# A change to a kernel

A Trainium2 kernel in raw Bass. Each change is traced through the code before it is run; then its result is given, and at the end why.

## The inputs

From the reference program:

~~~python
D_MODEL = 1024
BATCH = 1
SEQ = 256
DEPTH = 2
MLA_HEADS = 16
MLA_Q_RANK = 384
MLA_KV_RANK = 256
MLA_NOPE = 64
MLA_ROPE = 32
MLA_QK = MLA_NOPE + MLA_ROPE
MLA_V = 64
ROPE_THETA = 10000.0
Q_BLOCK = 128
GLA_HEADS = 4
GLA_DK = D_MODEL // 2 // GLA_HEADS
GLA_DV = D_MODEL // GLA_HEADS
GLA_GATE_RANK = 16
GLA_TAU = 16.0
GLA_CHUNK = 64
PEER_HEADS = 8
PEER_NKEYS = 128
PEER_EXPERTS = PEER_NKEYS * PEER_NKEYS
PEER_QDIM = 128
PEER_HALF = PEER_QDIM // 2
PEER_TOPK = 16
PEER_BLOCK = 128
NORM_EPS = 1e-6
N_MLA = (DEPTH + 1) // 2
N_GLA = DEPTH // 2
DEPTH_2 = 1
CHUNK = 64
D_CONV = 1024
CONV_WIDTH = 3
HEAD_DIM = 64
N_HEADS = 16
D_ATT = N_HEADS * HEAD_DIM
N_GROUPS = 4
EXPERTS_PER_GROUP = 8
N_EXPERTS = N_GROUPS * EXPERTS_PER_GROUP
TOP_K = 2
D_EXPERT = 512
MOE_BLOCK = 256
EPS = 1e-6
SPLITS = (D_CONV, D_CONV, D_CONV, D_ATT, D_ATT, D_ATT, N_HEADS, D_MODEL, D_MODEL)
D_IN_PROJ = sum(SPLITS)
_drawn_inputs = setup_inputs
def setup_inputs(seed=0):
    out = dict(first_inputs(seed))
    for name, value in second_inputs(seed + 1).items():
        if name != "x":
            out[name + "_2"] = value
    return out
def setup_inputs(seed=0):
    import zlib
    import numpy as np
    out = dict(_drawn_inputs(seed))
    spreads = {}
    factors = {'gla_b_g': 3.02, 'conv_b_2': 4.092, 'norm_final_g_2': 2.881}
    for name, (base, spread) in spreads.items():
        noise = np.random.default_rng([zlib.crc32(name.encode()), seed]).standard_normal(out[name].shape)
        drawn = base * np.exp(spread * noise) if base else spread * noise
        out[name] = __import__('jax').numpy.asarray(drawn.astype(out[name].dtype))
    for name, factor in factors.items():
        out[name] = (out[name] * factor).astype(out[name].dtype)
    return out
~~~

## The kernel

This version passes the check below. Parts that the changes do not touch are left out, as marked.

~~~python
import numpy as np
import concourse.bass as bass
from concourse import mybir
from contextlib import ExitStack
P = 128
S, D = 256, 1024
NT = S // P
KD = D // P
BANK = 512
EPS = 1e-6
NEG = -1e30
QR, KVR, ROPE, NOPE, DV = 384, 256, 32, 64, 64
H, QK = 16, NOPE + ROPE
HALF = ROPE // 2
GH, GDK, GDV, GR, CH = 4, 128, 256, 16, 64
# ... lines 16 to 20 left out
FH, FD = 16, 64
NG, EPG, NE, F = 4, 8, 32, 512
SLOTS = 32
ROUNDS = S // SLOTS
GANG = P // SLOTS
QUADS = NE // GANG
PLACES = 8
NW, PIECE = 5, 2048
RU, RV = 9, 9
# ... lines 30 to 37 left out
STAGES = BEFORE + [key for beside in BESIDE for key in beside] + AFTER
BETWEEN = [{-1: "v10", 0: "v11", 1: "gc0", 2: "gc1", 3: "gc2", 4: "gc3", 5: "ga0", 6: "ga1"},
           {-1: "ga2", 0: "ga3", 1: "yc0", 2: "yc1", 3: "oT0_0", 4: "oT0_1"}]
def attention_jobs(t, between={}):
# ... lines 42 to 44 left out
    for g in range(H // 2):
        jobs.append(f"T{t}_{g}")
        if g + 2 < H // 2:
            jobs.append(f"S{t}_{g + 2}")
        jobs += other(g) + [f"O{t}_{g}"]
# ... lines 50 to 52 left out
def stage_jobs(stage, v):
# ... lines 54 to 65 left out
    if stage == "mix":
# ... lines 67 to 72 left out
def attention_order(t):
    return [f"m{t}_{g}" for g in range(H // 2)]
def stage_steps(kind, stage, v):
    if kind == "dve":
        if stage == "mla":
            return ["xn", "cos_arg", "lat", "qn", "kn"] + attention_order(v) + [f"n{v}", "resid"]
        if stage == "route":
            return ["xn", "shift", "ready"]
        if stage == "gla":
            return ["xn", "abs", "b", "qd", "kd", "at", "state1", "on", "state2", "resid"]
        if stage == "mixa":
            return ["xn0"]
# ... lines 85 to 91 stand in the diff
        return ["exp"]
    if stage == "gla":
        return ["exp", "ln", "eb", "ekd"]
    if stage == "mixa":
        return []
    if stage == "mix":
        return ["exp", "ln"] + [f"e{t}_{g}" for t in range(2) for g in range(H // 2)] + ["sig"]
# ... lines 99 to 101 left out
    for key in STAGES:
# ... lines 103 to 106 left out
JOB = number(stage_jobs)
STEP = {kind: number(lambda s, v, kind=kind: stage_steps(kind, s, v)) for kind in ("dve", "act")}
def stage_rows(stage, v):
    if stage == "mla":
        return {"x1": 2, "down0": 4, "down1": 3, "cq": 2, "q0": 1, "q1": 1, "q2": 6, "kv0": 1, "kv1": 1, "kv2": 1,
                "kv3": 5, "qT1": 1, "qT3": 1, "kT1": 1,
                **{f"{m}{v}_{g}": 1 for g in range(H // 2) for m in "TO"}, "out0": 3, "out1": 4}
# ... lines 114 to 122 left out
def row_targets():
    out, n = [0] * len(JOB), 0
    for g, beside in enumerate(BESIDE):
        n = g * P + LAG + 1 if g else 0
        for key in beside:
            more = stage_rows(*key)
            for name in stage_jobs(*key):
                n += more.get(name, 0)
                out[JOB[key + (name,)] - 1] = n
# ... lines 132 to 145 left out
        at = ROW_TARGET[job - 2]
# ... lines 147 to 181 left out
PIECES = [(key, half) for key in STAGES for piece in stage_pieces(*key) for half in halves(*piece)]
def build(nc, a, out):
# ... lines 184 to 187 left out
    with ctx:
        def sb(name, shape, dt=f32):
            return ctx.enter_context(nc.sbuf_tensor(name, shape, dt))
        def sem(name):
            return ctx.enter_context(nc.semaphore(name))
# ... lines 193 to 197 left out
        before = sb("before", [P, P])
# ... lines 199 to 212 left out
        small = sb("small", [P, 256])
        rows = sb("rows", [P, (RU + RV) * D + NW * PIECE])
        ring = rows[:, (RU + RV) * D:].rearrange("p (s n) -> p s n", s=NW)
# ... lines 216 to 218 left out
        work = sb("work", [P, 8960])
# ... lines 220 to 227 left out
        def carve(region, at, *shape):
            n = int(np.prod(shape))
            v = region[:, at:at + n]
            if len(shape) == 2:
                v = v.rearrange("p (a b) -> p a b", a=shape[0])
            if len(shape) == 3:
                v = v.rearrange("p (a b c) -> p a b c", a=shape[0], b=shape[1])
            return v
        xn = carve(work, 0, D)
# ... lines 237 to 241 left out
        m_S = carve(work, 3360, 2, BANK)
        m_pT = carve(work, 4384, 2, BANK)
        m_o, m_oT = carve(work, 0, D), carve(work, 5408, H // 2, P)
# ... lines 245 to 249 left out
        k_V = carve(kept, 4096, NT, D)
# ... lines 251 to 263 left out
        g_v, g_r = carve(work, 3072, D), carve(work, 4096, D)
        g_z, g_e = carve(work, 5120, GH, P), carve(work, 5632, GH, P)
        g_o = carve(work, 5120, D)
        g_b, g_kd = carve(work, 6144, GH, P), carve(work, 6656, GH, P)
        g_kv = [carve(work, 0, D), carve(work, 6144, D)]
# ... lines 269 to 274 left out
        x_xT = carve(work, 0, KD, S)
        x_z = carve(work, 2048, KD, S + 2)
        x_q, x_k = carve(work, 4112, KD, S), carve(work, 6160, KD, S)
        x_v = carve(rows, 8192, NT, D)
        x_oT = carve(rows, 10240, KD, S)
        x_cum, x_f = diag[:, 2:4, :].rearrange("p a b -> p (a b)"), carve(kept, 3072, S)
        x_cc, x_cb = carve(rows, 0, KD, S), carve(rows, 2048, KD, S)
        x_cu = carve(rows, 4096, KD, S)
        x_gc, x_ga = x_cu, carve(kept, 0, KD, S)
        x_S, x_pT = (px[:, i, :].rearrange("p (a b) -> p a b", a=2) for i in range(2))
        x_bias = [carve(rows, 6144, H, P), carve(rows, 12288, H, S)]
# ... lines 286 to 291 stand in the diff
        e_P = carve(work, 5120, NT, P)
        e_Pw = carve(work, 5376, NT, P)
        e_PwT = carve(work, 5632, NT, P)
        e_silu = carve(kept, 4096, F)
        e_gain = px[:, 0, :]
        e_router = px[:, 1, 0:KD * (NG + NE)].rearrange("p (k n) -> p k n", k=KD)
        e_act = carve(work, 6144, F)
        e_actT = carve(kept, 4608, F // P, P)
        e_y = carve(work, 6656, D)
        e_lg = carve(work, 7680, NT, NG + NE)
        e_pg = carve(work, 7760, NT, 8)
        e_pe = carve(work, 7776, NT, EPG)
        e_oh = carve(work, 7792, NT, 8)
        e_A, e_W = carve(work, 7808, NT, NE), carve(work, 7872, NT, NE)
        e_rank = carve(work, 7936, 3, NE)
        e_iota = carve(work, 5888, S)
        e_top = carve(work, 8288, 2, 8)
        e_tmp = carve(work, 8304, 4, NE)
# ... lines 310 to 315 stand in the diff
        fin_gain = carve(kept, 5120, D)
        const_ready = sem("const_ready")
        loaded = sem("loaded")
        h_here = [sem(f"h_here{t}") for t in range(NT)]
        pos_here = sem("pos_here")
        weights = [sem(f"weights{i}") for i in range(NW)]
        filled = sem("filled")
        emptied = sem("emptied")
        dve_step = sem("dve_step")
        act_step = sem("act_step")
        dve_link = sem("dve_link")
        act_link = sem("act_link")
        u_here = [sem(f"u_here{i}") for i in range(RU)]
        v_here = [sem(f"v_here{i}") for i in range(RV)]
        u_used = sem("u_used")
        v_used = sem("v_used")
        gelu_ready = sem("gelu_ready")
        wgt_ready = sem("wgt_ready")
        diag_ready = sem("diag_ready")
# ... lines 335 to 340 stand in the diff
        e_X_read = sem("e_X_read")
        e_gu_filled = sem("e_gu_filled")
        e_silu_ready = sem("e_silu_ready")
        e_act_ready = sem("e_act_ready")
        e_turned = sem("e_turned")
        e_turned_read = sem("e_turned_read")
        e_y_filled = sem("e_y_filled")
        e_y_read = sem("e_y_read")
        e_added = sem("e_added")
        e_iota_ready = sem("e_iota_ready")
        fin_ready = sem("fin_ready")
        stored = sem("stored")
# ... lines 353 to 357 left out
        def job_bank(key, name):
            return psum[:, (JOB[key + (name,)] - 1) % NB, :]
        def piece_source(what, c0, n, k0, kn):
            if what[:-1].endswith("_gain"):
                return a[what.split("_")[0] + "_norm_g"][int(what[-1]):int(what[-1]) + 1, :].to_broadcast([P, D])
            if what == "mix_gain":
                return a["norm_mix_g_2"].to_broadcast([P, D])
            w = {"w_down": a["mla_w_down"], "w_uq": a["mla_w_uq"], "w_ukv": a["mla_w_ukv"], "mla_w_o": a["mla_w_o"],
                 "gla_w_in": a["gla_w_in"], "gla_w_o": a["gla_w_o"], "w_in_2": a["w_in_2"],
                 "w_conv_out": a["w_conv_out_2"], "w_att_out": a["w_att_out_2"], "w_out": a["w_out_2"]}.get(what)
            if w is None:
                w = a["peer_w_query"][int(what[-1])]
            return w[k0 * P:(k0 + kn) * P, c0:c0 + n].rearrange("(k p) n -> p k n", p=P)
# ... lines 371 to 378 stand in the diff
        def e_matrix(odd, m, e):
            at = 3 * GANG * odd + GANG * m + e
            return e_place(at).rearrange("p (k n) -> p k n", k=F // P if m == 2 else KD)
        def e_here(eng, r, i, odd, m):
            for e in range(GANG):
                at = 3 * GANG * odd + GANG * m + e
                half = r * QUADS // 2 + i
# ... lines 386 to 431 stand in the diff
            sp.wait_ge(dve_step, STEP["dve"][("moe", 0, "keys")])
            most = sp.value_load(e_cnt_i[0:1, 0:1], min_val=0, max_val=S)
            def rounds_from(r):
                if r < ROUNDS:
                    with sp.If(most > r * SLOTS):
                        with sp.Fori(0, QUADS // 2) as i:
                            for odd in range(2):
                                load_four(r, i, odd)
                        rounds_from(r + 1)
            rounds_from(1)
            for t in range(NT):
                sp.wait_ge(fin_ready, 17 + t)
                sp.dma_start(out[t * P:(t + 1) * P, :], e_out[:, t, :]).then_inc(stored, 16)
            sp.wait_ge(stored, 16 * NT)
        @block.gpsimd
        def _(pool):
# ... lines 448 to 473 left out
            def fetch_u(n):
                g, r = n // P, n % P
                if r == 0:
                    pool.wait_ge(dve_step, STEP["dve"][("route", g, "ready")])
                if n >= RU:
                    pool.wait_ge(u_used, n - RU + 1)
                pool.indirect_dma_start(out=u_rows[:, n % RU, :], out_offset=None, in_=a["peer_u"][g // 2],
                                        in_offset=bass.IndirectOffsetOnAxis(ap=idx[:, g % 2, r:r + 1], axis=0)
                                        ).then_inc(u_here[n % RU], 16)
            def fetch_v(n):
# ... lines 484 to 486 left out
                pool.indirect_dma_start(out=v_rows[:, n % RV, :], out_offset=None, in_=a["peer_v"][g // 2],
                                        in_offset=bass.IndirectOffsetOnAxis(ap=idx[:, g % 2, r:r + 1], axis=0)
# ... lines 489 to 494 left out
            pool.wait_ge(emptied, JOB[("mix", 0, "O1_7")])
            pool.iota(e_iota, [[1, S]], base=0, channel_multiplier=0, allow_small_or_imprecise_dtypes=True).then_inc(e_iota_ready, 1)
        @block.vector
        def _(dve):
            links = [0]
            def link(ins):
                links[0] += 1
                ins.then_inc(dve_link, 1)
                dve.wait_ge(dve_link, links[0])
            def V(name, key):
                dve.sem_inc(dve_step, 1)
                done_names.append(key + (name,))
# ... lines 507 to 509 left out
            def got(key, name):
                last_got[0] = JOB[key + (name,)]
                rows_done.upto(last_got[0] - 1)
                dve.wait_ge(emptied, last_got[0])
            def act_got(key, name, job):
                rows_done.upto(JOB[key + (job,)])
                dve.wait_ge(act_step, STEP["act"][key + (name,)])
            def part(i, n):
                rows_done.part(last_got[0], i, n)
            def rstd(col, n, count):
                s = small[:, col:col + n]
                link(V_.tensor_scalar(s, s, 1.0 / count, EPS, ALU.mult, ALU.add))
                inverse_root(s, n)
            def inverse_root(s, n):
# ... lines 524 to 534 stand in the diff
                rstd(0, 1, D)
                link(V_.scalar_tensor_tensor(dst, src, small[:, 0:1], gain, ALU.mult, ALU.mult))
            piece = [0]
            def gain_piece():
                n = next(i for i in range(piece[0], len(PIECES)) if "gain" in PIECES[i][1][0])
                piece[0] = n + 1
                dve.wait_ge(weights[n % NW], 16 * (n // NW + 1))
                return piece_view(n)
            def attend(key, t, Sb, scale, bias=None, divide_0_behind=None):
                w = (t + 1) * P
                for g in range(H // 2):
                    s = Sb[:, g % 2, 0:2 * w].rearrange("p (a w) -> p a w", a=2)
                    low = small[:, 8 + 2 * (g % 2):10 + 2 * (g % 2)]
                    rows_done.upto(JOB[key + (f"S{t}_{g}",)] - 1)
                    if g >= 2:
                        dve.wait_ge(filled, JOB[key + (f"T{t}_{g - 2}",)])
                    dve.wait_ge(filled, JOB[key + (f"S{t}_{g}",)])
                    bank = job_bank(key, f"S{t}_{g}")[:, 0:2 * w].rearrange("p (a w) -> p a w", a=2)
                    h0, h1 = heads_of(g)
                    more = mask[:, 2 * P - w:].unsqueeze(1).to_broadcast([P, 2, w]) if bias is None else bias[:, h0:h1 + 1:2, :]
                    link(V_.scalar_tensor_tensor(s, bank, -scale, more, ALU.mult, ALU.add))
                    link(V_.tensor_reduce(low, s, X, ALU.min))
                    V(f"m{t}_{g}", key)
                    if g == divide_0_behind:
                        divide(key, 0, x_o[0])
            def divide(key, t, o):
                got(key, f"O{t}_7")
                den = small[:, 128 + H * t:128 + H * (t + 1)]
                o3 = o.rearrange("p (h d) -> p h d", h=H)
                link(V_.reciprocal(den, den))
                link(V_.tensor_tensor(o3, o3, den.unsqueeze(2).to_broadcast([P, H, DV]), ALU.mult))
                V(f"n{t}", key)
            def mla(t):
                key = ("mla", t)
                dve.wait_ge(h_here[t], 16)
                norm(h[:, t, :], xn, gain_piece())
                V("xn", key)
                dve.wait_ge(pos_here, 16)
                tr, pf = m_trig, small[:, 16:17]
# ... lines 574 to 593 left out
                for c, (o, n) in enumerate(((0, QR), (QR, KVR))):
                    last = V_.tensor_tensor_reduce(out=m_q.rearrange("p h d -> p (h d)")[:, o:o + n], in0=m_lat[:, o:o + n], in1=m_lat[:, o:o + n],
                                                   scale=1.0 / n, scalar=0.0, op0=ALU.mult, op1=ALU.add,
                                                   accum_out=small[:, 2 + c:3 + c])
# ... lines 598 to 734 left out
            def row(n):
                if n >= P + LAG and (n - LAG) % P == 0:
                    add_experts((n - LAG) // P - 1)
                if n < NU:
# ... lines 739 to 741 left out
                    V_.tensor_tensor_reduce(out=u, in0=u, in1=px[:, g % 2, :], scale=1.0, scalar=0.0, op0=ALU.mult,
                                            op1=ALU.add, accum_out=hid[:, r:r + 1]).then_inc(u_used, 1)
# ... lines 744 to 758 left out
            def gla(t):
# ... lines 760 to 768 left out
                dve.wait_ge(act_step, STEP["act"][key + ("ln",)])
                link(V_.scalar_tensor_tensor(g_z, g_z, 0.0, g_e, ALU.min, ALU.subtract))
                link(V_.tensor_scalar(g_z, g_z, 1.0 / TAU, None, ALU.mult))
                for hh in range(GH):
                    for c in range(2):
                        cs = slice(c * CH, (c + 1) * CH)
# ... lines 775 to 778 left out
                dve.wait_ge(act_step, STEP["act"][key + ("eb",)])
# ... lines 780 to 783 left out
                dve.wait_ge(act_step, STEP["act"][key + ("ekd",)])
# ... lines 785 to 818 left out
                link(V_.tensor_tensor(h[:, t, :], h[:, t, :], xn, ALU.add))
                V("resid", key)
            mix_gain = []
            def mixa(v):
                mix_gain.append(gain_piece())
                norm(h[:, 0, :], x_xn, mix_gain[0])
                V("xn0", ("mixa", 0))
            def mix(v):
                key = ("mix", 0)
                got(("mixa", 0), "x01")
                norm(h[:, 1, :], x_xn, mix_gain[0])
                V("xn1", key)
                got(key, "f")
                link(V_.scalar_tensor_tensor(x_nf_(), x_f[0:FH], -1.0, x_f[0:FH], ALU.mult, ALU.max))
                V("abs", key)
# ... lines 834 to 838 left out
                V("cum", key)
# ... lines 840 to 842 left out
                for c in range(KD):
# ... lines 844 to 849 left out
                V("convy", key)
                got(key, f"fb{H // 2 - 1}")
                later = causal.unsqueeze(1).to_broadcast([P, H, P])
                V_.tensor_tensor(x_bias[0], x_bias[1][:, :, 0:P], later, ALU.add)
                link(V_.tensor_tensor(x_bias[1][:, :, P:S], x_bias[1][:, :, P:S], later, ALU.add))
                V("bias", key)
# ... lines 856 to 859 left out
                dve.wait_ge(act_step, STEP["act"][key + ("sig",)])
                link(V_.tensor_tensor(x_yc, x_yc, x_gc, ALU.mult))
                for i in range(4):
                    got(key, f"ya{i}")
                    cs = slice(2 * i, 2 * i + 2)
                    link(V_.tensor_tensor(x_ya[:, cs, :], x_ya[:, cs, :], x_ga[:, cs, :], ALU.mult))
# ... lines 866 to 887 stand in the diff
                mx, den = small[:, 60:62], small[:, 62:64]
                link(V_.tensor_reduce(mx, lg, X, ALU.max))
                link(V_.tensor_tensor(g4, lg, mx.unsqueeze(2).to_broadcast([P, NT, NG]), ALU.subtract))
                V("gshift", key)
                act_got(key, "gexp", "r1")
                link(V_.tensor_reduce(den, g4, X, ALU.add))
                link(V_.reciprocal(den, den))
                link(V_.tensor_tensor(g4, g4, den.unsqueeze(2).to_broadcast([P, NT, NG]), ALU.mult))
                le = e_lg[:, :, NG:].rearrange("p t (g e) -> p t g e", g=NG)
                iota8 = iota16[:, 0:8].unsqueeze(1).to_broadcast([P, NT, 8])
# ... lines 898 to 910 left out
                oh = e_oh[:, :, 0:NG]
                link(V_.tensor_tensor(e_le, le, oh.unsqueeze(3).to_broadcast([P, NT, NG, EPG]), ALU.mult))
                link(V_.tensor_reduce(e_pe, e_le.rearrange("p t g e -> p t e g"), X, ALU.add))
                link(V_.tensor_reduce(mx, e_pe, X, ALU.max))
                link(V_.tensor_tensor(e_pe, e_pe, mx.unsqueeze(2).to_broadcast([P, NT, EPG]), ALU.subtract))
                V("eshift", key)
# ... lines 917 to 919 left out
                link(V_.tensor_tensor(e_pe, e_pe, den.unsqueeze(2).to_broadcast([P, NT, EPG]), ALU.mult))
# ... lines 921 to 927 left out
                sm = small[:, 64:66].unsqueeze(2)
# ... lines 929 to 936 left out
                link(V_.tensor_tensor(y8, x8, each(e_top[:, :, 1:2]), ALU.mult))
                V_.tensor_tensor(a8, a8, x8, ALU.add)
                link(V_.tensor_tensor(w8, w8, y8, ALU.add))
                full = [P, NT, NG, EPG]
                for dst, x in ((e_A, a8), (e_W, w8)):
                    last = V_.tensor_tensor(dst.rearrange("p t (g e) -> p t g e", g=NG), x.unsqueeze(2).to_broadcast(full),
# ... lines 943 to 948 stand in the diff
                link(V_.tensor_scalar(tmp, e_A, -1000.0, 1000.0, ALU.mult, ALU.add))
                link(V_.tensor_tensor(rk, rk, tmp, ALU.add))
                link(V_.tensor_reduce(e_cnt[:, 0:1], e_rank[:, NT, :], X, ALU.max))
                link(V_.tensor_copy(e_cnt_i[:, 0:1], e_cnt[:, 0:1]))
                V("keys", key)
                def four(r, i, odd):
                    n = r * QUADS + 2 * i + odd
                    first = isinstance(n, int) and n == 0
# ... lines 957 to 959 left out
                    full = [P, NT, GANG, SLOTS]
                    cs = bass.ds(GANG * (2 * i + odd), GANG)
                    slot = e_iota[:, r * SLOTS:(r + 1) * SLOTS].unsqueeze(1).unsqueeze(1).to_broadcast(full)
                    pick = e_P.rearrange("p t (e s) -> p t e s", e=GANG)
                    made = V_.tensor_tensor(pick, slot, rk[:, :, cs].unsqueeze(3).to_broadcast(full), ALU.is_equal)
                    made.then_inc(e_P_made, 1)
                    dve.wait_ge(e_P_made, n + 1)
                    V_.tensor_tensor(e_Pw.rearrange("p t (e s) -> p t e s", e=GANG), pick,
                                     e_W[:, :, cs].unsqueeze(3).to_broadcast(full), ALU.mult).then_inc(e_P_ready, 1)
                    dve.wait_ge(e_silu_ready, n + 1)
                    dve.wait_ge(e_gu_filled, 2 * n + 2)
# ... lines 971 to 973 left out
                for i in range(QUADS // 2):
                    for odd in range(2):
                        four(0, i, odd)
                        if i == 0 and odd == 0:
                            most = dve.value_load(e_cnt_i[0:1, 0:1], min_val=0, max_val=S)
                def rounds_from(r):
                    if r < ROUNDS:
                        with dve.If(most > r * SLOTS):
                            with dve.Fori(0, QUADS // 2) as i:
                                for odd in range(2):
                                    four(r, i, odd)
                            dve.wait_ge(e_added, QUADS * (r + 1))
                            rounds_from(r + 1)
                rounds_from(1)
                dve.wait_ge(e_added, QUADS)
                link(V_.tensor_tensor(h[:, 0, :], h[:, 0, :], psum[:, 0:2, :].rearrange("p a b -> p (a b)"), ALU.add))
                V("sum0", key)
                link(V_.tensor_tensor(h[:, 1, :], h[:, 1, :], psum[:, 2:4, :].rearrange("p a b -> p (a b)"), ALU.add))
                link(V_.tensor_tensor_reduce(out=e_out[:, 1, :], in0=h[:, 1, :], in1=h[:, 1, :], scale=1.0, scalar=0.0, op0=ALU.mult,
                                             op1=ALU.add, accum_out=small[:, 71:72]))
                dve.wait_ge(act_step, STEP["act"][key + ("square0",)])
                rstd(70, NT, D)
                dve.wait_ge(fin_ready, 16)
                for t in range(NT):
                    link(V_.scalar_tensor_tensor(e_out[:, t, :], h[:, t, :], small[:, 70 + t:71 + t], fin_gain, ALU.mult, ALU.mult))
                    dve.sem_inc(fin_ready, 1)
# ... lines 1000 to 1012 left out
        def _(act):
            A_ = nc.scalar
            done_jobs, done_steps, links = [], [], [0]
            def empty(key, name, *moves):
                act.wait_ge(filled, JOB[key + (name,)])
# ... lines 1018 to 1020 left out
                last.then_inc(emptied, 1)
# ... lines 1022 to 1026 left out
            def copy(key, name, dst, cols=None, scale=1.0, func=ACT.Copy, parts=P):
                src = job_bank(key, name)
                if cols is not None:
                    src = src[:, 0:cols]
                src = src[0:parts]
                n = len(dst.shape)
                if n == 3:
                    src = src.rearrange("p (a b) -> p a b", a=dst.shape[1])
                empty(key, name, (dst, src, func, scale, None))
            def seen(key, name):
                act.wait_ge(dve_step, STEP["dve"][key + (name,)])
# ... lines 1038 to 1040 left out
            def link(ins):
                links[0] += 1
                ins.then_inc(act_link, 1)
                act.wait_ge(act_link, links[0])
            def attend(key, t, Sb, pT, o, other=lambda g: None):
                w = (t + 1) * P
                def exps(g):
                    seen(key, f"m{t}_{g}")
                    for e in range(2):
# ... lines 1050 to 1053 left out
                        if e == 0:
                            last.then_inc(emptied, 1)
# ... lines 1056 to 1071 left out
            def mla(t):
# ... lines 1073 to 1083 left out
                for i in range(4):
                    src = job_bank(key, f"kv{i}").rearrange("p (h d) -> p h d", h=4)
# ... lines 1086 to 1120 left out
            def row(n):
# ... lines 1122 to 1127 left out
                if 0 <= n < NU:
# ... lines 1129 to 1132 left out
                    A_.activation(diag[:, n % DIAGS, :], ident[:], ACT.Copy, scale=wgt[:, n % P:n % P + 1]).then_inc(diag_ready, 1)
            rows_done = Rows(row)
            def gla(t):
# ... lines 1136 to 1150 left out
                act.wait_ge(act_step, STEP["act"][key + ("exp",)])
# ... lines 1152 to 1157 left out
                for hh in range(GH):
                    for c in range(2):
                        cs = slice(c * CH, (c + 1) * CH)
# ... lines 1161 to 1178 left out
            def mix(v):
# ... lines 1180 to 1183 left out
                def four(m, dst, **how):
                    for i in range(4):
                        copy(key, f"{m}{i}", dst[:, 2 * i:2 * i + 2, :], **how)
                four("cc", x_cc)
                seen(key, "abs")
                nf = x_xn[0:FH, 0:S]
                A("exp", key, A_.activation(nf, nf, ACT.Exp, scale=-1.0))
                act.wait_ge(act_step, STEP["act"][key + ("exp",)])
# ... lines 1192 to 1194 left out
                four("q", x_q, scale=FD ** -0.5)
                four("k", x_k)
                for i in range(H // 2):
                    copy(key, f"fb{i}", x_bias[1][:, 2 * i:2 * i + 2, :])
                def values(i, t):
                    copy(key, f"v{i}{t}", x_v[:, t, i * BANK:(i + 1) * BANK])
                def quarter(m, i, dst):
                    copy(key, f"{m}{i}", dst[:, 2 * i:2 * i + 2, :])
                def turned(t, i):
                    copy(key, f"oT{t}_{i}", x_oT[:, 4 * i:4 * i + 4, t * P:(t + 1) * P])
                def conv_out(i):
                    seen(key, "convy")
                    quarter("yc", i, x_yc)
                def between(t, g):
# ... lines 1209 to 1211 left out
                    elif name in ("oT0_0", "oT0_1"):
                        turned(0, int(name[4]))
                    elif name in ("yc0", "yc1"):
                        conv_out(int(name[2]))
                    elif name:
# ... lines 1217 to 1221 left out
                act.wait_ge(emptied, JOB[key + ("ga3",)])
                A_.activation(x_gc, x_gc, ACT.Sigmoid)
                A("sig", key, A_.activation(x_ga, x_ga, ACT.Sigmoid))
                conv_out(2)
                for i in range(2):
                    turned(1, i)
                conv_out(3)
# ... lines 1229 to 1235 stand in the diff
                    if t:
# ... lines 1237 to 1243 stand in the diff
                g4, e8 = e_pg[:, :, 0:NG], e_pe
                A("gexp", key, A_.activation(g4, g4, ACT.Exp))
                seen(key, "eshift")
                A("eexp", key, A_.activation(e8, e8, ACT.Exp))
                copy(key, "rank", e_rank, 3 * NE)
                def four(r, i, odd):
                    n = r * QUADS + 2 * i + odd
# ... lines 1251 to 1254 left out
                    act.wait_ge(e_gu_filled, 2 * n + 1)
# ... lines 1256 to 1260 left out
                    for c in range(2):
                        act.wait_ge(e_y_filled, 2 * n + c + 1)
                        A_.activation(e_y[:, c * BANK:(c + 1) * BANK], psum[:, 4 + c, :], ACT.Copy).then_inc(e_y_read, 1)
                act.wait_ge(dve_step, STEP["dve"][key + ("keys",)])
                most = act.value_load(e_cnt_i[0:1, 0:1], min_val=0, max_val=S)
                for i in range(QUADS // 2):
                    for odd in range(2):
                        four(0, i, odd)
                def rounds_from(r):
                    if r < ROUNDS:
                        with act.If(most > r * SLOTS):
                            with act.Fori(0, QUADS // 2) as i:
                                for odd in range(2):
                                    four(r, i, odd)
                            rounds_from(r + 1)
                rounds_from(1)
                seen(key, "sum0")
                A("square0", key, A_.activation(e_out[:, 0, :], h[:, 0, :], ACT.Square, accum_out=small[:, 70:71]))
            act.dma_start(pos_i[:, :], a["positions"]).then_inc(pos_here, 16)
            for dst, src in ((lat_gain[:, 0:QR], a["mla_g_q_lat"].to_broadcast([P, QR])),
# ... lines 1281 to 1290 left out
                act.dma_start(dst, src).then_inc(loaded, 16)
# ... lines 1292 to 1306 left out
        def _(pe):
            mm, tp = nc.tensor.matmul, nc.tensor.transpose
            done_jobs, piece = [], [0]
            def idle(n):
                for _ in range(n):
                    mm(psum[:, 7, 0:2 * P], ones[:], mask[:], start=True, stop=True)
            def seen(key, name):
                pe.wait_ge(dve_step, STEP["dve"][key + (name,)])
            def got(key, name):
                pe.wait_ge(emptied, JOB[key + (name,)])
            def open_bank(key, name):
                n = JOB[key + (name,)]
                if n > NB:
                    pe.wait_ge(emptied, n - NB)
# ... lines 1321 to 1325 left out
            class Weight:
# ... lines 1327 to 1336 left out
                def at(self, k):
                    n = next(n for n in reversed(self.parts) if PIECES[n][1][4] <= k)
                    if n not in self.here:
                        self.here.add(n)
                        pe.wait_ge(weights[n % NW], 16 * (n // NW + 1))
                    return piece_view(n)[:, k - PIECES[n][1][4], :]
            def transposes(key, name, sources):
                bank, at = open_bank(key, name), 0
                for s in sources:
                    parts, n = s.shape[1], s.shape[0]
                    last = tp(bank[0:parts, at:at + n], s, ident[0:n, 0:n])
                    at += n
                close(key, name, last)
            def chunks(x, i):
                return [x[:, c * P:(c + 1) * P] for c in range(4 * i, 4 * i + 4)]
# ... lines 1352 to 1362 left out
            def attend(key, t, score, Sb, pT, vals, other=lambda g: None):
# ... lines 1364 to 1371 left out
                for g in range(H // 2):
                    pe.wait_ge(act_step, STEP["act"][key + (f"e{t}_{g}",)])
# ... lines 1374 to 1434 left out
            def route(v):
# ... lines 1436 to 1445 left out
                def scores(i):
                    bank = open_bank(key, f"s{i}")
                    for j in range(4):
                        hh, c = 4 * (i // 2) + j, i % 2
                        half = slice(c * 64, (c + 1) * 64)
# ... lines 1451 to 1478 left out
            def gla(t):
# ... lines 1480 to 1501 left out
                for hh in range(GH):
                    for c in range(2):
                        cs = slice(c * CH, (c + 1) * CH)
# ... lines 1505 to 1507 left out
                for c in range(2):
                    cs = slice(c * CH, (c + 1) * CH)
# ... lines 1510 to 1517 left out
                for i in range(2):
                    bank = open_bank(key, f"o{i}")
                    for e in range(2):
                        hh = 2 * i + e
                        for c in range(2):
                            cs = slice(c * CH, (c + 1) * CH)
# ... lines 1524 to 1539 left out
            def mix(v):
# ... lines 1541 to 1561 left out
                def between(t, g):
# ... lines 1563 to 1565 left out
                    elif name in ("oT0_0", "oT0_1"):
                        turned(0, int(name[4]))
                    elif name in ("yc0", "yc1"):
                        conv_out(int(name[2]))
                    elif name:
                        quarter_T(name[:2], int(name[2]), x_xT)
                w, bank = Weight(), open_bank(key, "f")
                for k in range(KD):
                    last = mm(bank[0:FH, 0:S], w.at(k), x_xT[:, k, :], start=k == 0, stop=k == KD - 1)
# ... lines 1575 to 1578 left out
                seen(key, "cum")
# ... lines 1580 to 1588 left out
                for t in range(NT):
                    def score(g, banks, w):
                        for e, hh in enumerate(heads_of(g)):
                            half = slice(hh % 2 * FD, (hh % 2 + 1) * FD)
                            last = mm(banks[e], x_q[half, hh // 2, t * P:(t + 1) * P], x_k[half, hh // 2, 0:w], start=True, stop=True)
                        return last
                    attend(key, t, score, x_S, x_pT, lambda kt, hh: x_v[:, kt, hh * FD:(hh + 1) * FD],
# ... lines 1596 to 1604 left out
                for t in range(NT):
                    for i, w in enumerate(ws):
                        bank = open_bank(key, f"o{i}{t}")
                        for k in range(KD):
                            if k % 2 == 0 and t == i == 0:
                                seen(key, f"m{k // 2}")
                            last = mm(bank, x_yc[:, k, t * P:(t + 1) * P], w.at(k), start=k == 0, stop=k == KD - 1)
# ... lines 1612 to 1624 stand in the diff
                idle(16)
                seen(key, "picked")
                bank = open_bank(key, "rank")
                mm(bank[:, 0:NE], before[:], e_A[:, 0, :], start=True, stop=True)
                mm(bank[:, NE:2 * NE], ones[:], e_A[:, 0, :], start=True, stop=False)
                mm(bank[:, NE:2 * NE], before[:], e_A[:, 1, :], start=False, stop=True)
                mm(bank[:, 2 * NE:3 * NE], ones[:], e_A[:, 0, :], start=True, stop=False)
                close(key, "rank", mm(bank[:, 2 * NE:3 * NE], ones[:], e_A[:, 1, :], start=False, stop=True))
                got(key, "rank")
                def four(r, i, odd):
                    n = r * QUADS + 2 * i + odd
                    first = isinstance(n, int) and n == 0
                    last_four = isinstance(n, int) and n == QUADS - 1
                    if first:
                        idle(4)
                    pe.wait_ge(e_P_ready, n + 1)
                    for q in range(2):
                        for c in range(4):
                            for t in range(NT):
                                ch = 4 * q + c
                                last = mm(psum[:, 4 + q, c * P:(c + 1) * P], hn[:, t, ch * P:(ch + 1) * P], e_P[:, t, :],
                                          start=t == 0, stop=t == NT - 1)
                        last.then_inc(e_X_filled, 1)
                    for m in range(2):
                        e_here(pe, r, i, odd, m)
                        for k in range(KD):
                            if m == 0 and k % 4 == 0:
                                pe.wait_ge(e_X_read, 2 * n + k // 4 + 1)
                            for e in range(GANG):
                                cs = slice(e * SLOTS, (e + 1) * SLOTS)
                                last = mm(psum[cs, 6 + m, :], e_xT[:, k, cs], e_matrix(odd, m, e)[:, k, :],
                                          start=k == 0, stop=k == KD - 1)
                        last.then_inc(e_gu_filled, 1)
                    for t in range(NT):
                        last = tp(psum[:, 4, t * P:(t + 1) * P], e_Pw[:, t, :], ident[:])
                    last.then_inc(e_turned, 1)
                    pe.wait_ge(e_act_ready, n + 1)
                    for j in range(F // P):
                        last = tp(psum[:, 6, j * P:(j + 1) * P], e_act[:, j * P:(j + 1) * P], ident[:])
# ... lines 1664 to 1672 stand in the diff
                                last = mm(psum[cs, 4 + c, :], e_actT[:, j, cs], e_matrix(odd, 2, e)[:, j, c * BANK:(c + 1) * BANK],
                                          start=j == 0, stop=j == F // P - 1)
                        last.then_inc(e_y_filled, 1)
                    for c in range(2):
                        pe.wait_ge(e_y_read, 2 * n + c + 1)
                        for t in range(NT):
                            last = mm(psum[:, 2 * t + c, :], e_PwT[:, t, :], e_y[:, c * BANK:(c + 1) * BANK],
                                      start=first, stop=True, skip_group_check=True)
                    last.then_inc(e_added, 1)
                for i in range(QUADS // 2):
                    for odd in range(2):
                        four(0, i, odd)
                most = pe.value_load(e_cnt_i[0:1, 0:1], min_val=0, max_val=S)
                def rounds_from(r):
                    if r < ROUNDS:
                        with pe.If(most > r * SLOTS):
                            with pe.Fori(0, QUADS // 2) as i:
                                for odd in range(2):
                                    four(r, i, odd)
# ... lines 1692 to 1694 left out
            run = {"mla": mla, "route": route, "gla": gla, "mixa": mixa, "mix": mix, "moe": moe}
# ... lines 1696 to 1703 left out
            assert done_jobs == list(JOB), [x for x in zip(done_jobs, JOB) if x[0] != x[1]][:2]
def kernel(**inputs):
# ... lines 1706 to 1710 left out
    def cols(v, k):
# ... lines 1712 to 1741 left out
~~~

## The check

Each version is built for the chip and then run in the instruction-level simulator with its race detector on. The run must end, and the outputs must be finite and agree with the reference within bounds. A version can fail by a data race, a semaphore race, a deadlock, NaN or inf, wrong values, a read of memory that it has not written, or a refusal by the build. The simulator fills memory that was never written with NaN and refuses most reads of bytes that still belong to an earlier tile.

## Change 1, to the kernel above

~~~diff
--- before.py
+++ after.py
@@ -85,7 +85,7 @@
         if stage == "mix":
             return (["xn1", "abs", "cum", "convy", "bias"] + attention_order(0) + attention_order(1)[:4] + ["n0"]
                     + attention_order(1)[4:] + ["n1"] + [f"m{i}" for i in range(4)] + ["resid0"])
-        return ["xn0", "resid1", "xn1", "gshift", "eshift", "picked", "keys", "sum0"]
+        return ["router", "rstd0", "xn0", "resid1", "rstd1", "gshift", "eshift", "picked", "xn1", "keys", "sum0"]
     if stage == "mla":
         return ["trig"] + [f"e{v}_{g}" for g in range(H // 2)]
     if stage == "route":
@@ -286,6 +286,7 @@
         x_o = [carve(kept, 3328 + t * D, D) for t in range(NT)]
         x_xn = carve(kept, 2048, D)
         x_yc, x_ya = x_cc, x_xT
+        x_out = [carve(work, 6144, D), carve(work, 4096, D)]
         hn = carve(work, 0, NT, D)
         e_xT = carve(work, 2048, KD, P)
         e_X = carve(work, 3072, 2, D)
@@ -310,6 +311,8 @@
         e_gtop = carve(work, 8432, NT, 8)
         e_gval = carve(work, 8448, NT, 1)
         e_le = carve(work, 8456, NT * NG, EPG).rearrange("p (t g) e -> p t g e", t=NT)
+        e_rgain = small[:, 208:208 + KD]
+        e_rstd = small[:, 216:216 + NT]
         e_cnt = sb("e_cnt", [P, 2])
         e_cnt_i = sb("e_cnt_i", [P, 2], i32)
         e_out = carve(work, 3072, NT, D)
@@ -335,6 +338,7 @@
         experts_added = sem("experts_added")
         e_given = sem("e_given")
         e_w = [sem(f"e_w{i}") for i in range(PLACES)]
+        e_half = sem("e_half")
         e_P_made = sem("e_P_made")
         e_P_ready = sem("e_P_ready")
         e_X_filled = sem("e_X_filled")
@@ -371,8 +375,10 @@
         def piece_view(n):
             _, (what, c0, cols, _, _, kn) = PIECES[n]
             if "gain" in what:
-                return ring[:, n % NW, 0:D]
-            return ring[:, n % NW, 0:kn * cols].rearrange("p (k n) -> p k n", k=kn)
+                return ring[:, slot_of(n), 0:D]
+            return ring[:, slot_of(n), 0:kn * cols].rearrange("p (k n) -> p k n", k=kn)
+        def slot_of(n):
+            return (n - len(PIECES)) % NW
         def e_place(at):
             return (rows[:, 12288:16384], rows[:, 16384:20480], rows[:, 4096:8192], kept[:, 0:4096],
                     rows[:, 20480:24576], rows[:, 24576:28672], rows[:, 0:4096], rows[:, 8192:12288])[at % PLACES]
@@ -386,46 +392,56 @@
                 eng.wait_ge(e_w[at % PLACES], 16 * (3 * half + at // PLACES + 1))
         @block.sync
         def _(sp):
+            def load_matrix(i, odd, m, e, cs=slice(0, None), here=None):
+                w = (a["w_e_gate_2"], a["w_e_up_2"], a["w_e_down_2"])[m]
+                src = w[bass.ds(GANG * (2 * i + odd) + e, 1), :, :].rearrange("e (p k) n -> p (e k) n", p=P)
+                at = 3 * GANG * odd + GANG * m + e
+                sp.dma_start(e_matrix(odd, m, e)[:, :, cs], src[:, :, cs]).then_inc(here or e_w[at % PLACES], 16)
             sp.dma_start(h[:, 0, :], a["x"][0:P, :]).then_inc(h_here[0], 16)
             for n, (key, (what, c0, cols, last, k0, kn)) in enumerate(PIECES):
+                if n == len(PIECES) - 4:
+                    sp.wait_ge(emptied, JOB[("mix", 0, "O1_7")])
+                    sp.dma_start(e_gain, a["norm_ffn_g_2"].to_broadcast([P, D])).then_inc(e_given, 16)
+                    sp.dma_start(e_router, a["w_router"].rearrange("(k p) n -> p k n", p=P)).then_inc(e_given, 16)
+                    sp.dma_start(e_rgain.unsqueeze(2), a["norm_ffn_g_2"].rearrange("o (k p) -> p k o", p=P), allow_slow_non_contiguous=True).then_inc(e_given, 16)
+                    load_matrix(0, 0, 0, 0)
                 if n >= NW:
                     old_key, old = PIECES[n - NW]
                     sp.wait_ge(emptied, JOB[(("mix", 0) if old[0] == "mix_gain" else old_key) + (old[3],)])
                 sp.dma_start(piece_view(n), piece_source(what, c0, cols, k0, kn)).then_inc(weights[n % NW], 16)
-            sp.wait_ge(emptied, JOB[("mix", 0, "O1_7")])
-            sp.dma_start(e_gain, a["norm_ffn_g_2"].to_broadcast([P, D])).then_inc(e_given, 16)
-            sp.dma_start(e_router, a["w_router"].rearrange("(p k) n -> p k n", p=P)).then_inc(e_given, 16)
             def first_free(at):
                 if at in (2, 3):
                     sp.wait_ge(dve_step, STEP["dve"][("mix", 0, "m3")])
                 elif at == 7:
-                    sp.wait_ge(dve_step, STEP["dve"][("moe", 0, "resid1")])
+                    sp.wait_ge(emptied, JOB[("mix", 0, "ya3")])
                 elif at == 6:
                     sp.wait_ge(emptied, JOB[("mix", 0, "o11")])
                 elif at:
                     turns = {1: (0,), 4: (1, 2), 5: (3, 4)}[at]
-                    ends = [max(n for n in range(len(PIECES)) if n % NW == s) for s in turns]
+                    ends = [max(n for n in range(len(PIECES)) if slot_of(n) == s) for s in turns]
                     sp.wait_ge(emptied, max(JOB[("mix", 0, PIECES[n][1][3])] for n in ends))
             def load_four(r, i, odd):
                 n = r * QUADS + 2 * i + odd
-                begin = isinstance(n, int) and n == 0
+                last_four = isinstance(n, int) and n == QUADS - 1
                 for m in range(3):
+                    if isinstance(n, int) and n == 0 and m < 2:
+                        for e in ((1, 2, 3), (3, 0, 1, 2))[m]:
+                            first_free(GANG * m + e)
+                            load_matrix(i, odd, m, e)
+                        if m == 1:
+                            sp.dma_start(fin_gain, a["norm_final_g_2"].to_broadcast([P, D])).then_inc(fin_ready, 16)
+                        continue
+                    if m == 0:
+                        sp.wait_ge(e_gu_filled, 2 * n)
+                    elif m == 1:
+                        sp.wait_ge(e_y_filled, 2 * n)
+                    else:
+                        sp.wait_ge(e_gu_filled, 2 * n + 1)
+                    if last_four and m == 2:
+                        for e in range(GANG):
+                            load_matrix(i, odd, m, e, slice(0, BANK), e_half)
                     for e in range(GANG):
-                        if begin and m < 2:
-                            first_free(GANG * m + e)
-                        elif e == 0:
-                            if m == 0:
-                                sp.wait_ge(e_gu_filled, 2 * n)
-                            elif m == 1:
-                                sp.wait_ge(e_y_filled, 2 * n)
-                            else:
-                                sp.wait_ge(e_gu_filled, 2 * n + 1)
-                        w = (a["w_e_gate_2"], a["w_e_up_2"], a["w_e_down_2"])[m]
-                        src = w[bass.ds(GANG * (2 * i + odd) + e, 1), :, :].rearrange("e (p k) n -> p (e k) n", p=P)
-                        at = 3 * GANG * odd + GANG * m + e
-                        sp.dma_start(e_matrix(odd, m, e), src).then_inc(e_w[at % PLACES], 16)
-                    if begin and m == 1:
-                        sp.dma_start(fin_gain, a["norm_final_g_2"].to_broadcast([P, D])).then_inc(fin_ready, 16)
+                        load_matrix(i, odd, m, e, slice(BANK if last_four and m == 2 else 0, None))
             for i in range(QUADS // 2):
                 for odd in range(2):
                     load_four(0, i, odd)
@@ -524,11 +540,10 @@
                 y, half = small[:, 80:80 + n], small[:, 100:100 + n]
                 link(V_.tensor_scalar(half.bitcast(i32), s.bitcast(i32), 1, None, ALU.logical_shift_right))
                 link(V_.tensor_scalar(y.bitcast(i32), half.bitcast(i32), -1.0, float(0x5f3759df), ALU.mult, ALU.add))
-                for _ in range(3):
+                for i in range(3):
                     link(V_.scalar_tensor_tensor(half, y, -0.5, y, ALU.mult, ALU.mult))
                     link(V_.tensor_tensor(half, half, s, ALU.mult))
-                    link(V_.scalar_tensor_tensor(y, half, 1.5, y, ALU.add, ALU.mult))
-                link(V_.tensor_copy(s, y))
+                    link(V_.scalar_tensor_tensor(s if i == 2 else y, half, 1.5, y, ALU.add, ALU.mult))
             def norm(src, dst, gain):
                 link(V_.tensor_tensor_reduce(out=dst, in0=src, in1=src, scale=1.0, scalar=0.0, op0=ALU.mult,
                                              op1=ALU.add, accum_out=small[:, 0:1]))
@@ -866,22 +881,32 @@
                     link(V_.tensor_tensor(x_yc[:, cs, :], x_yc[:, cs, :], x_ya[:, cs, :], ALU.add))
                     V(f"m{i}", key)
                 got(key, "o10")
-                link(V_.tensor_tensor(h[:, 0, :], h[:, 0, :], x_v[:, 0, :], ALU.add))
+                link(V_.tensor_tensor(h[:, 0, :], h[:, 0, :], x_out[0], ALU.add))
                 V("resid0", key)
             def x_nf_():
                 return x_xn[0:FH, 0:S]
             def moe(v):
                 key = ("moe", 0)
                 link(V_.memset(e_pg, -1.0))
-                dve.wait_ge(e_given, 32)
+                dve.wait_ge(e_given, 48)
+                link(V_.tensor_tensor(e_router, e_router, e_rgain.unsqueeze(2).to_broadcast([P, KD, NG + NE]), ALU.mult))
+                V("router", key)
+                def normed(t):
+                    link(V_.scalar_tensor_tensor(hn[:, t, :].rearrange("q (k p) -> q p k", k=KD),
+                                                 h[:, t, :].rearrange("q (p k) -> q p k", k=KD), e_rstd[:, t:t + 1],
+                                                 e_gain.rearrange("q (p k) -> q p k", k=KD), ALU.mult, ALU.mult))
+                    V(f"xn{t}", key)
                 for t in range(NT):
                     if t:
                         got(("mix", 0), "o11")
-                        link(V_.tensor_tensor(h[:, 1, :], h[:, 1, :], x_v[:, 1, :], ALU.add))
+                        link(V_.tensor_tensor(h[:, 1, :], h[:, 1, :], x_out[1], ALU.add))
                         V("resid1", key)
-                    norm(h[:, t, :].rearrange("q (p k) -> q p k", k=KD), hn[:, t, :].rearrange("q (k p) -> q p k", k=KD),
-                         e_gain.rearrange("q (p k) -> q p k", k=KD))
-                    V(f"xn{t}", key)
+                    link(V_.tensor_tensor_reduce(out=hn[:, t, :], in0=h[:, t, :], in1=h[:, t, :], scale=1.0, scalar=0.0,
+                                                 op0=ALU.mult, op1=ALU.add, accum_out=e_rstd[:, t:t + 1]))
+                    rstd(216 + t, 1, D)
+                    V(f"rstd{t}", key)
+                    if t == 0:
+                        normed(0)
                 got(key, "r1")
                 lg = e_lg[:, :, 0:NG]
                 g4 = e_pg[:, :, 0:NG]
@@ -943,6 +968,7 @@
                                             oh.unsqueeze(3).to_broadcast(full), ALU.mult)
                 link(last)
                 V("picked", key)
+                normed(1)
                 got(key, "rank")
                 rk = e_rank[:, 0:NT, :]
                 tmp = e_tmp[:, 0:NT, :]
@@ -1229,7 +1255,7 @@
                 four("ya", x_ya)
                 for t in range(NT):
                     for i in range(2):
-                        copy(key, f"o{i}{t}", x_v[:, t, i * BANK:(i + 1) * BANK])
+                        copy(key, f"o{i}{t}", x_out[t][:, i * BANK:(i + 1) * BANK])
             def moe(v):
                 key = ("moe", 0)
                 for t in range(NT):
@@ -1237,7 +1263,8 @@
                         act.wait_ge(filled, JOB[key + ("x10",)])
                     for i in range(2):
                         copy(key, f"x{t}{i}", e_X[:, t, :].rearrange("p (k n) -> p k n", k=KD)[:, 4 * i:4 * i + 4, :])
-                    copy(key, f"r{t}", e_lg[:, t, :], NG + NE)
+                    seen(key, f"rstd{t}")
+                    copy(key, f"r{t}", e_lg[:, t, :], NG + NE, scale=e_rstd[:, t:t + 1])
                     if t == 0:
                         table_for(ACT.Exp)
                 seen(key, "gshift")
@@ -1612,13 +1639,15 @@
                         close(key, f"o{i}{t}", last)
             def moe(v):
                 key = ("moe", 0)
-                pe.wait_ge(e_given, 32)
                 for t in range(NT):
                     if t == 1:
                         idle(9)
-                    seen(key, f"xn{t}")
+                        seen(key, "resid1")
+                    else:
+                        seen(("mix", 0), "resid0")
                     for i in range(2):
-                        transposes(key, f"x{t}{i}", chunks(hn[:, t, :], i))
+                        transposes(key, f"x{t}{i}", chunks(h[:, t, :], i))
+                    seen(key, "router")
                     got(key, f"x{t}1")
                     x = e_X[:, t, :].rearrange("p (k n) -> p k n", k=KD)
                     project(key, f"r{t}", lambda k: x[:, k, :], lambda k: e_router[:, k, :], KD, NG + NE)
@@ -1664,9 +1693,12 @@
                     last.then_inc(e_turned, 1)
                     pe.wait_ge(e_turned_read, 2 * n + 2)
                     if last_four:
-                        idle(18)
-                    e_here(pe, r, i, odd, 2)
+                        pe.wait_ge(e_half, 16 * GANG)
+                    else:
+                        e_here(pe, r, i, odd, 2)
                     for c in range(2):
+                        if last_four and c == 1:
+                            e_here(pe, r, i, odd, 2)
                         for j in range(F // P):
                             for e in range(GANG):
                                 cs = slice(e * SLOTS, (e + 1) * SLOTS)
~~~

### Trace

**Step 1. The hunks, in order.**
- DVE moe steps become router, rstd0, xn0, resid1, rstd1, gshift, eshift, picked, xn1, keys, sum0.
- New `x_out`: work 6144:7168 and 4096:5120.
- New `e_rgain` = small 208:216 and `e_rstd` = small 216:218; new semaphore `e_half`.
- Ring slots go by `slot_of(n)`.
- SP: `load_matrix`; the given loads, a third one and matrix 0 move before piece len-4; `first_free(7)` waits on `ya3`; load order changes; the last down load is split.
- `inverse_root` writes `s` directly.
- DVE: `resid0` and `resid1` read `x_out`; the router is scaled by the gain; `normed` is split off, t=1 after picked.
- ACT: o copies go to `x_out`; r copies are scaled by `e_rstd`.
- PE: transposes h, waits on resid and router; waits on `e_half`, and `idle(18)` goes.

**Step 2. Step counts.** Do the emitted V calls match the list? DVE emits router; for t=0 rstd0 and xn0; for t=1 resid1 and rstd1; then gshift, eshift, picked, `normed(1)` = xn1, keys, sum0. The eleven names agree in order.

**Step 3. Router arithmetic.** PE now transposes `chunks(h[:, t, :], i)`, so chunk k, partition p is feature 128k+p. The router loads as `(k p) n -> p k n` and the gain as `o (k p) -> p k o`, the same index. Logit = rstd · Σ h·gain·w, equal to the old one up to rounding. A top-k flip would need a near tie. `hn` keeps the old order: `hn[k*128+p] = h[8p+k]`, with `e_gain` viewed as (p k), matching expert weights `(p k)`.

**Step 4. New operands.** `e_rstd[:, t:t+1]` is the `accum_out` of a [P,1] slice, then `rstd(216 + t, 1, D)` works on the same column. In `inverse_root`, trip i=2 reads `s` in `half*s`, links, and then writes `s` from `half` and `y`; no later read of old `s`. An ACT Copy with a [P,1] scale already occurs for `diag`. The body of `empty` (1018-1020) is left out. The gain DMA has [P,8,1] on both sides: 1024 four-byte elements, far below 65,535 per engine. Other users of small 208:218 during late mix are not printed.

**Step 5. e_given.** Three DMAs give 48, and DVE waits for 48, the full sum. PE lost its wait for 32; does it still see the router? It has `seen(key, "router")`, which follows the linked multiply after the 48. DVE alone reads `e_gain`.

**Step 6. x_out aliases.** x_out[0] 6144:7168 lies over x_q (4112:6160) and x_k (6160:8208). PE reads those in the scores; ACT writes only after `filled` o00, later in PE order. x_out[1] 4096:5120 also touches the x_z tail (to 4112), last read before `convy`, which ACT has seen. Iota writes 5888:6144, ending where x_out[0] begins; `e_P` begins at 5120, where x_out[1] ends. `e_X[:, 1, :]` is exactly 4096:5120: may ACT overwrite x_out[1] before resid1 reads it? x10 is filled only after PE's `seen(key, "resid1")`, and ACT waits for it. `e_X[:, 0, :]` 3072:4096 lies over finished x_z only. `e_act` and `e_y` over x_out[0] come long after resid0.

**Step 7. h and hn.** PE's t=0 transposes wait on mix resid0, which follows the linked add. Afterwards DVE only reads h until the sum after `e_added`. `hn[:, 0]` covers x_ya, whose last reader is DVE before m3, linked. Expert matmuls read `hn` after `e_P_ready`, which follows xn1 and keys.

**Step 8. Waiting cycles.** ACT's r0 waits on rstd0, which needs resid0 (o10) and the three DMAs, which need O1_7. ACT's r1 waits on rstd1, needing resid1 and o11. All these ACT copies are earlier. PE at x00 waits on resid0, already reachable. No cycle appears there.

**Step 9. Ring renaming.** n and n-5 have the same slot and the same `weights[n % NW]`, so old reuse waits still guard the right bytes. The last five pieces take slots 0 to 4. Place 1 (16384:20480) includes ring slot 0 (18432:20480), place 4 slots 1 and 2, place 5 slots 3 and 4; `first_free` now uses `slot_of`. Aliases in omitted lines cannot be judged.

**Step 10. SP stops early at len-4: deadlock?** w_out has 8192 words per partition, four pieces of 2048, so the last four would be w_out; `stage_pieces` is left out. The eight before would serve yc and ya. yc0 and yc1, used inside attention, then have their pieces issued ahead of the wait. Piece len-4 reuses the slot of len-9, a yc3 or ya piece, emptied after O1_7 anyway. Nothing needed for O1_7 sits behind the wait. Matrix 0 goes to rows 12288:16384, x_bias[1]: DVE's last read is in m1_7, followed by e1_7, then O1_7 emptied.

**Step 11. Place 7 earlier.** Rows 8192:12288 hold x_v and x_oT. Resid no longer reads x_v. x_v is read by the O matmuls and x_oT by the ya matmuls; ACT's ya3 increment follows their filled count. Places 2 and 3 keep m3, place 6 keeps o11.

**Step 12. First four.** Matrix 0 early; then 1, 2, 3; then 7, 4, 5, 6: eight places, one increment of 16 on each `e_w`. Down for n=0 waits `e_gu_filled` ≥ 1 and fills places 0..3, giving 32; `e_here` expects 16·(0+1+1)=32. For n=1 the waits are gu 2, y 2, gu 3, as before. In Fori rounds `isinstance` is false and the plain branch runs.

**Step 13. Last four, n=7, m=2.** at=20..23, places 4..7. First halves 0:512 raise `e_half` to 64; second halves 512:1024 raise each `e_w` once. PE waits 64 = 16·4, the full sum, uses columns 0:512 at c=0, and calls `e_here` before c=1 reads 512:1024. The `e_w` totals stay three per pair, so later rounds' values hold. Both halves are issued after `e_gu_filled` 15, after the gate matmuls left those places. Round 1 reloads places 4..7 only after `e_y_filled` 16, past both c. Removing `idle(18)` drops writes to bank 7 that nobody reads.

**Step 14. Weighing.** No fault follows from the printed lines. The riskiest new access is ACT's write of `e_X[:, 1, :]` over x_out[1], closed by PE's `seen(key, "resid1")` ahead of x10. What remains open is unprinted: other users of small 208:218, the piece list and the builder's acceptance of the narrow gain DMA. The forecast is that the version passes.

Verdict before the run: it passes the check (chance of passing: 86 in 100).

### Result

The version passed the check. It also gave the right result on a Trainium2 chip.

## Why change 1 passed

A near version failed with a data race:

~~~text
RaceCondition: Single-core race (core 0)
WRITE(work) without proper synchronization with prior op WRITE(work) which is Pool instruction #1060, but this WRITE is only synchronized with Pool instructions through #35.
Prior Instruction I-5318 :  PL Iota wait:S[emptied]>=271 out=[dt.float32@work_set+5888:[[8960, 128], [1, 256]]] pattern=[[1, 256]] base=0 channel_multiplier=0  update:S[e_iota_ready]++1
Current Instruction I-11473 : ACT Activation wait:S[filled]>=281 out=[dt.float32@work_set+5632:[[8960, 128], [1, 512]]] in=[dt.float32@psum_set+2048:[[4096, 128], [1, 512]], 0, 1, 0] func=ActivationFunctionType.Copy  update:S[emptied]++1
~~~

From that version to this one:

~~~diff
--- before.py
+++ after.py
@@ -287,5 +287,5 @@
         x_xn = carve(kept, 2048, D)
         x_yc, x_ya = x_cc, x_xT
-        x_out = carve(work, 5120, NT, D)
+        x_out = [carve(work, 6144, D), carve(work, 4096, D)]
         hn = carve(work, 0, NT, D)
         e_xT = carve(work, 2048, KD, P)
@@ -882,5 +882,5 @@
                     V(f"m{i}", key)
                 got(key, "o10")
-                link(V_.tensor_tensor(h[:, 0, :], h[:, 0, :], x_out[:, 0, :], ALU.add))
+                link(V_.tensor_tensor(h[:, 0, :], h[:, 0, :], x_out[0], ALU.add))
                 V("resid0", key)
             def x_nf_():
@@ -900,5 +900,5 @@
                     if t:
                         got(("mix", 0), "o11")
-                        link(V_.tensor_tensor(h[:, 1, :], h[:, 1, :], x_out[:, 1, :], ALU.add))
+                        link(V_.tensor_tensor(h[:, 1, :], h[:, 1, :], x_out[1], ALU.add))
                         V("resid1", key)
                     link(V_.tensor_tensor_reduce(out=hn[:, t, :], in0=h[:, t, :], in1=h[:, t, :], scale=1.0, scalar=0.0,
@@ -1256,5 +1256,5 @@
                 for t in range(NT):
                     for i in range(2):
-                        copy(key, f"o{i}{t}", x_out[:, t, i * BANK:(i + 1) * BANK])
+                        copy(key, f"o{i}{t}", x_out[t][:, i * BANK:(i + 1) * BANK])
             def moe(v):
                 key = ("moe", 0)
~~~

The place most likely to break is where the out-projection copies land. Pool is released once `emptied` reaches `JOB[("mix", 0, "O1_7")]`, 271 in the message, and its iota writes `e_iota`, work 5888:6144. ACT's `o` copies come later and wait only on `filled`, so no line orders them against Pool.

The near version had `x_out = carve(work, 5120, NT, D)`, so `x_out[:, 0, :]` was 5120:6144. Its second half, 5632:6144, is the ACT write in the message (wait `filled` >= 281), and it shares 5888:6144 with the iota. The message supplies the rule: a write must be synchronized with a prior overlapping write by another engine, and ACT was synchronized with Pool only through #35, not #1060. By the code, a copy after the iota would also have destroyed the slot numbers that `four` reads.

The line that keeps it right is `x_out = [carve(work, 6144, D), carve(work, 4096, D)]`. Its ranges, 6144:7168 and 4096:5120, leave 5888:6144 untouched. The second is also `e_X[:, 1, :]`. There ACT waits for `filled` of `x10`, which PE fills only after `seen(key, "resid1")`, so DVE has finished reading.

The trace in hindsight. The forecast was right. Step 6 decided it: "Iota writes 5888:6144, ending where x_out[0] begins". It compared addresses only and did not say that Pool and ACT are unordered there; step 14 ranked the `e_X` alias as riskiest instead.

Step 7: "DVE only reads h until the sum" is false, since `resid1` writes `h[:, 1, :]`; PE's `seen(key, "resid1")` guards it. Also in step 7, "covers x_ya" is false: `hn[:, 0]` is 0:1024 and `x_ya` is 0:2048.

Step 10 inferred the piece list from the weight's shape, since `stage_pieces` is left out. Steps 4 and 9 left unprinted users of `small` and of `rows` open. The result settles that the builder accepts the gain DMA and that the checker finds no conflict in these places.

To carry over. When a staging buffer moves into shared scratch, compare its exact column range with everything another engine writes there early, such as an iota released by one semaphore, and find a wait that orders the two or a gap that separates them.
